# Gated recurrent layer followed by windowed attention, with layer norms

A Trainium2 kernel in Tile, and a series of changes to it. Each change is traced through the code, then its result is given.

The kernel streams weight blocks from HBM, splits each into a high and a low `F32R` part on ScalarE and VectorE, and multiplies them on TensorE into PSUM tiles of the pools `pj`, `lv` and `mm`. A `Stream` object issues the projections in sequence; between them `step` resumes side chains, which are generators whose `yield` gives a pause in ticks. For each of 16 heads, `head_chain`, `visit0`, `states` and `normed` build the decayed keys and queries, the attention blocks, the state update and the normalised output. Flags in `ready` and the tick counts fix the order in which these chains issue their instructions, and tile slots are reused once all accesses to the earlier tile are done. The `z` tiles then project the result, and a running mean and variance feed the layer norm before the attention layer.

## The inputs

The reference program's inputs, by name, type and shape:

~~~text
x_prompt: float32 [1, 256, 2048]
x_sample: float32 [8, 8, 2048]
state_hgrn: float32 [1, 8, 16, 128, 128]
cache_swa_k: float32 [1, 8, 128, 4, 64]
cache_swa_v: float32 [1, 8, 128, 4, 64]
meta_tokens: float32 [16, 2048]
hgrn_w_in: float32 [1, 2048, 8192]
hgrn_lb_logits: float32 [3, 2048]
hgrn_norm_w: float32 [1, 16, 128]
hgrn_w_out: float32 [1, 2048, 2048]
swa_w_in: float32 [1, 2048, 4608]
swa_sinks: float32 [1, 32]
swa_w_out: float32 [1, 2048, 2048]
ln_g: float32 [2, 2048]
ln_b: float32 [2, 2048]
~~~

## The kernel

This version passes the check below. Parts that the changes do not touch are left out, as marked.

~~~python
import math
from contextlib import ExitStack
import numpy as np
import concourse.bass as bass
import concourse.tile as tile
from concourse import mybir
from concourse.masks import make_identity
F32 = mybir.dt.float32
F32R = mybir.dt.float32r
U8 = mybir.dt.uint8
AF = mybir.ActivationFunctionType
ALU = mybir.AluOpType
AX = mybir.AxisListType
PSUM = bass.MemoryType.PSUM
P = 128
D = 2048
KT = D // P
NP = 272
NS = 64
T = NP + NS
TX = T + 2
TM = 16
TY = T - TM
H = 16
ALPHA = (2.0 * 2) ** 0.25
LN_EPS = 1e-5
RMS_EPS = 1e-6
KC = 4
NKC = KT // KC
BIG = 1e30
def level_masks():
    m = np.zeros((P, 5 * 96 + 384), np.float32)
    for p in range(P):
        g, s = divmod(p, 32)
        for li in range(5):
            w = 1 << li
            for blk in range(3):
                for c in range(32):
                    r = (c // (2 * w)) * 2 * w + w - 1
                    tree = r - w + 1 <= s <= r and r <= c <= r + w - 1
                    if blk < 2:
                        ok = tree
                    else:
                        if g == 3:
                            ok = False
                        elif g == 0:
                            ok = tree and s < 16 and c < 16
                        elif c % 8 == 7:
                            ok = w == 8 and s // 8 == c // 8
                        else:
                            ok = tree and w < 8 and s // 8 == c // 8
                    m[p, li * 96 + blk * 32 + c] = ok
        for blk in range(3):
            for j in range(4):
                for c in range(32):
# ... lines 56 to 59 left out
                    else:
                        ok = s <= c and g < 3 and (max(s, c) < 16 if g == 0 else s // 8 == c // 8)
                    m[p, 480 + blk * 128 + j * 32 + c] = ok
    return m
# ... lines 64 to 85 left out
class Stream:
    def __init__(self, env):
        self.e = env
        self.seq = []
        self.cseq = []
        self.i = 0
        self.nr = 0
        self.nc = 0
        self.nh = 0
        self.tick = 0
        self.side = []
    def add(self, tiles, kouter=False, last_first=True):
        if kouter:
            o = [(t, kc) for kc in range(NKC) for t in tiles]
            self.seq += o
            self.cseq += o
            return
        for t in tiles:
            self.cseq += [(t, kc) for kc in range(NKC)]
            ks = list(range(NKC))
            self.seq += [(t, kc) for kc in (ks[-1:] + ks[:-1] if last_first else ks)]
    def spawn(self, g, w=0):
        self.side.append([self.tick + w, g])
    def raw(self, n, eng=None):
        e = self.e
        while self.nr < min(n, len(self.cseq)):
            t, kc = self.cseq[self.nr]
            rk = t.get("rk", 2)
            if kc % rk == 0:
                r = t.get("pool", e.wraw).tile([P, rk * KC, P], F32, tag="raw", name=f"raw_{t['name']}_{kc}")
# ... lines 116 to 124 left out
    def conv_hi(self, n):
        e = self.e
        while self.nh < min(n, len(self.cseq)):
            t, kc = self.cseq[self.nh]
            self.raw(self.nh + 1)
            hi = t.get("cv", e.cv)(kc).tile([P, KC, P], F32R, tag="whi", name=f"whi_{t['name']}_{kc}")
            e.nc.scalar.copy(hi, t["raw", kc])
            t["hi", kc] = hi
            self.nh += 1
    def conv(self, n):
        e = self.e
        while self.nc < min(n, len(self.cseq)):
            t, kc = self.cseq[self.nc]
            self.conv_hi(self.nc + 1)
            lo = t.get("cv", e.cv)(kc).tile([P, KC, P], F32R, tag="wlo", name=f"wlo_{t['name']}_{kc}")
            hi = t.pop(("hi", kc))
            e.nc.vector.tensor_tensor(lo, t.pop(("raw", kc)), hi.bitcast(F32), op=ALU.subtract)
            t["hl", kc] = (hi, lo)
            self.nc += 1
    def add_rows(self, t):
        self.cseq += [(t, k) for k in range(KT)]
        self.seq += [(t, k) for k in range(KT)]
    def step(self):
        self.tick += 1
        ran = 0
        for ent in list(self.side):
            if ent[0] <= self.tick and ran < 2:
                w = next(ent[1], None)
                ran += w != 0
# ... lines 154 to 157 left out
    def drain(self):
        while self.side:
            self.step()
    def run(self):
        e = self.e
        nc = e.nc
        while self.i < len(self.seq):
# ... lines 165 to 169 left out
            if t.get("rows"):
                while ("hl", kc) not in t:
                    self.conv(self.nc + 1)
                t["rows"](t, kc)
                self.i += 1
                continue
            if "ps" not in t:
                bank, tag = t.get("bank", (e.pj, "pj"))
                t["ps"] = bank.tile([P, 512], F32, tag=tag, name=f"pj_{t['name']}")
                t["done"] = 0
            n0, n = t["t0"], t["n"]
            ps = t["ps"][:, :n]
            while ("hl", kc) not in t:
                self.conv(self.nc + 1)
            hi, lo = t.pop(("hl", kc))
# ... lines 185 to 201 left out
def hybrid_trunk(tc, x_prompt, x_sample, state_hgrn, cache_k, cache_v, meta, w_in0, lb_logits, norm_w, w_out0,
# ... lines 203 to 209 left out
    with es:
        es.enter_context(tc.manual_schedule())
        pool = lambda name, bufs=1, **kw: es.enter_context(tc.tile_pool(name=name, bufs=bufs, **kw))
        cp = pool("const")
        xps = ExitStack()
        xp = xps.enter_context(tc.tile_pool(name="xhl", bufs=1, side="right"))
# ... lines 216 to 218 left out
        e.pj = pool("pj", 3, space=PSUM)
        lv = pool("lv", 2, space=PSUM)
        mm = pool("mm", 3, space=PSUM)
        def ct(name, shape, dt=F32):
            return cp.tile(shape, dt, tag=name, name=name)
        def pm(name):
            return mm.tile([P, 512], F32, tag="mm", name=name)
        xh = [xp.tile([P, TX], F32R, tag=f"xh{k}", name=f"xh{k}") for k in range(KT)]
        xl = [xp.tile([P, TX], F32R, tag=f"xl{k}", name=f"xl{k}") for k in range(KT)]
# ... lines 228 to 234 left out
        def split(hi, lo, src):
            nc.scalar.copy(hi, src)
            nc.vector.tensor_tensor(lo, src, hi.bitcast(F32), op=ALU.subtract)
        oes = ExitStack()
        oh, ol = [], []
        def open_oh():
            op0 = oes.enter_context(tc.tile_pool(name="ohl0", bufs=1, side="right"))
            oh.extend(op0.tile([P, T], F32R, tag=f"oh{k}", name=f"oh{k}") for k in range(KT))
            ol.extend(op0.tile([P, T], F32R, tag=f"ol{k}", name=f"ol{k}") for k in range(KT))
        hes = ExitStack()
        hp1 = hes.enter_context(tc.tile_pool(name="hg1", bufs=1))
        hp = hes.enter_context(tc.tile_pool(name="hg2", bufs=2))
        xes = ExitStack()
        xin = xes.enter_context(tc.tile_pool(name="xin", bufs=1, side="right"))
        wst = xes.enter_context(tc.tile_pool(name="wst", bufs=9, side="right"))
        def tile_of(name, col, w, hi, lo, epi, t0=0, n=T):
            return {"name": name, "col": col, "w": w, "xh": hi, "xl": lo, "epi": epi, "t0": t0, "n": n}
        xc = {}
        def load_x(c0, parts=1):
            t = xin.tile([P, 3, 4 * P], F32, tag=f"xin{c0}", name=f"xin{c0}")
# ... lines 255 to 264 left out
        def busy(n):
            for _ in range(n):
                nc.tensor.matmul(pw[:, 0:128], ones, ones, start=True, stop=True)
# ... lines 268 to 281 left out
        mkf = hp1.tile([P, 1024], F32, tag="vm", name="mkf")
        cst = ct("cst", [P, 8])
        pw = pm("pw")
        busy(8)
        ready = {}
        hd = {}
        one = {}
        for nm, w in (("f", 384), ("qp", 384), ("iT", 384), ("at", 3 * 132), ("a32", 96), ("sq0", 288),
                      ("sq1", 288), ("qi0", 177), ("qi1", 177), ("w64", 72)):
            one[nm] = hp1.tile([P, w], F32, tag=nm, name=nm)
            nc.gpsimd.memset(one[nm], 1.0 if nm == "w64" else 0.0)
        kx, qx = ([], []), ([], [])
        for par in range(2):
            for q in range(1, 4):
                for l, nm, w in ((kx, "kx", 384), (qx, "qx", 384)):
                    l[par].append(hp1.tile([P, w], F32, tag=f"{nm}{q}_{par}", name=f"{nm}{q}_{par}"))
                    nc.gpsimd.memset(l[par][-1], 0.0)
        K2 = hp1.tile([P, P], F32, tag="K2", name="K2")
# ... lines 300 to 308 left out
        def prologue():
# ... lines 310 to 339 left out
            e.DC = 7
            while st.nc < 12:
                yield 0
            xes.close()
# ... lines 344 to 346 left out
        def padded(dst, src, func):
            func(dst[:, 0:272], src[:, 0:272])
            func(dst[:, 288:352], src[:, 272:336])
        def head_state(h):
            if h not in hd:
                hd[h] = dict(one, sq=one[f"sq{h % 2}"], qi=one[f"qi{h % 2}"])
            return hd[h]
        def epi_f(h):
            def epi(ps):
# ... lines 356 to 358 left out
                kr = hp.tile([P, 384], F32, tag="kr", name=f"kr{h}")
                d["kr"] = kr
                def chain():
                    yield 2
                    nc.vector.tensor_scalar(f, f, oml[:, h:h + 1], lb[:, h:h + 1], op0=ALU.mult, op1=ALU.add)
                    nc.vector.tensor_scalar(kr, f, -1.0, 1.0, op0=ALU.mult, op1=ALU.add)
                st.spawn(chain())
            return epi
        def epi_q(h):
            def epi(ps):
                d = head_state(h)
                padded(d["qp"], ps, lambda o, i: nc.scalar.copy(o, i))
                st.spawn(head_chain(h))
            return epi
        def epi_i(h):
            def epi(ps):
                d = head_state(h)
                padded(d["iT"], ps, lambda o, i: nc.scalar.copy(o, i))
                ready["i", h] = True
            return epi
        def epi_g(h):
            def epi(ps):
                d = head_state(h)
                sg = hp.tile([P, T], F32, tag="sg", name=f"sg{h}", bufs=3)
                nc.scalar.activation(sg, ps, AF.Sigmoid)
                d["sg"] = sg
                def chain():
                    yield 2
                    nc.vector.tensor_tensor(sg, sg, ps, op=ALU.mult)
                    ready["g", h] = True
                st.spawn(chain())
            return epi
        def halves(t, o, m, n, second=False, b0=0):
            v = t[:, o:o + n].rearrange("p (b two m) -> p b two m", two=2, m=m)
            return v[:, b0:, 1 if second else 0, :]
        def update(k, q, m, tot, n, k2=None, q2=None, nq=None):
            nb = n // (2 * m)
            tt = tot[:, 0:2 * nb].rearrange("p (b two) -> p b two", two=2)
            b0 = nb // 2 if nq else 0
            if k2 is not None:
                nc.scalar.copy(halves(k2, 0, m, n, True), halves(k, 0, m, n, True))
            nc.vector.tensor_tensor(halves(k if k2 is None else k2, 0, m, n), halves(k, 0, m, n),
                                    tt[:, :, 1:2].to_broadcast([P, nb, m]), op=ALU.mult)
            if q2 is not None and not nq:
                nc.scalar.copy(halves(q2, m - 1, m, n, True), halves(q, m - 1, m, n, True))
            nc.vector.tensor_tensor(halves(q if q2 is None else q2, m - 1, m, n, b0=b0),
                                    halves(q, m - 1, m, n, b0=b0),
                                    tt[:, b0:, 0:1].to_broadcast([P, nb - b0, m]), op=ALU.mult)
        def total(h, m, tot, n):
            nb = n // (2 * m)
            o = hp.tile([P, nb], F32, tag=f"tot{2 * m}", name=f"tot{h}_{2 * m}")
            tt = tot[:, 0:2 * nb].rearrange("p (b two) -> p b two", two=2)
            nc.vector.tensor_tensor(o, tt[:, :, 0], tt[:, :, 1], op=ALU.mult)
            return o
        def visit0(h, pa=None):
            if pa is not None:
                for li in range(4):
                    level(hd[h], pa, 96 * li, li)
            if 1 <= h <= H:
                wide_levels(h - 1)
            if h >= 2:
                output(h - 2)
            if 1 <= h <= H:
                d = hd[h - 1]
                d["pk"], d["pv"] = pm(f"pk{h - 1}"), pm(f"pv{h - 1}")
                for j in range(3):
                    nc.tensor.transpose(d["pk"][:, j * P:(j + 1) * P],
                                        (d["kr"] if j < 2 else d["kk"][3])[:, j * P:(j + 1) * P], ident)
                for j in range(3):
                    nc.tensor.transpose(d["pv"][:, j * P:(j + 1) * P], d["iT"][:, j * P:(j + 1) * P], ident)
            if h >= 2:
                st.spawn(normed(h - 2), 1)
        def due(h):
            return all(n < 0 or n >= H or (nm, n) in ready
                       for nm, n in (("i", h - 1), ("b", h - 1), ("at", h - 2), ("S", h - 2)))
        def level(d, pl, o, li, wide=True):
            k, q = d["kk"][min(li, 3)], d["qq"][min(li, 3)]
            for blk in range(3):
                for j in range(4 if blk < 2 else 3 if wide else 1):
                    c = blk * 128 + j * 32
                    nc.tensor.matmul(pl[32 * j:32 * j + 32, o + blk * 32:o + blk * 32 + 32], k[:, c:c + 32],
                                     q[:, c:c + 32], start=True, stop=True, tile_position=(0, 32 * j),
                                     skip_group_check=True)
        def wide_levels(h):
            d = hd[h]
            kk, qq = d["kk"], d["qq"]
            pb = d["pb"] = lv.tile([P, 512], F32, tag="lv", name=f"lv{h}_b")
# ... lines 446 to 457 left out
        def output(h):
            d = hd[h]
            s0, sq, qi, S, V = d["s0"], d["sq"], d["qi"], d["S"], d["V"]
            at = d["at"].rearrange("p (b w) -> p b w", b=3)
            po = d["po"] = pm(f"po{h}")
            for s in range(3):
                for j in range(4):
                    b = 3 * (j - 1) + s
                    if j == 0 or b == 8:
                        if j and s == 2 or j == 0 and s == 0:
                            c = 128 if j else 145
                            nc.tensor.matmul(po[32 * j:32 * j + 32, 256:384], qi[:, c:c + 32], S[:, 1, :],
                                             start=j == 0, stop=False, tile_position=(0, 32 * j),
                                             skip_group_check=True)
                        continue
                    nc.tensor.matmul(po[32 * j:32 * j + 32, 256:384], sq[:, 32 * b:32 * b + 32], s0[:, b, :],
                                     start=s == 0, stop=False, tile_position=(0, 32 * j), skip_group_check=True)
            for j, c in enumerate((0, 32, 56, 80)):
                nc.tensor.matmul(po[32 * j:32 * j + 32, 256:384], at[:, 2, c:c + 32], V[:, 2, :],
                                 start=False, stop=True, tile_position=(0, 32 * j), skip_group_check=True)
            nc.tensor.matmul(po[:, 128:256], at[:, 1, 0:128], V[:, 1, :], start=True, stop=False,
                             skip_group_check=True)
            nc.tensor.matmul(po[:, 128:256], qi[:, 0:128], S[:, 0, :], start=False, stop=True, skip_group_check=True)
            nc.tensor.matmul(po[:, 0:128], at[:, 0, 0:128], V[:, 0, :], start=True, stop=True, skip_group_check=True)
        def pick(d, pl, o, li, wide=True):
            a32 = d["a32"]
            m0 = li * 96
            r = 96 if wide else 32
            nc.vector.copy_predicated(a32[:, 0:64], mk[:, m0:m0 + 64], pl[:, o:o + 64])
            nc.vector.copy_predicated(a32[0:r, 64:96], mk[0:r, m0 + 64:m0 + 96], pl[0:r, o + 64:o + 96])
        def attended(h):
            d = hd[h]
            pb, a32 = d["pb"], d["a32"]
            at = d["at"].rearrange("p (b w) -> p b w", b=3)
            pick(d, pb, 0, 4, wide=False)
            for a in range(2):
                nc.scalar.copy(at[64 * a:64 * a + 32, 0:2, 64 * a + 32:64 * a + 64],
                               pb[64 * a:64 * a + 32, 96:160].rearrange("p (b w) -> p b w", b=2))
            nc.scalar.copy(at[0:64, 0:2, 64:128], pb[0:64, 160:288].rearrange("p (b w) -> p b w", b=2))
            for blk in range(3):
                o = 1 if blk < 2 else 0
                nc.vector.copy_predicated(
                    at[:, blk, o:o + 128].rearrange("p (j w) -> p j w", w=32),
                    mk[:, 480 + blk * 128:608 + blk * 128].rearrange("p (j w) -> p j w", w=32),
                    a32[:, blk * 32:blk * 32 + 32].unsqueeze(1).to_broadcast([P, 4, 32]))
            ready["at", h] = True
        def head_chain(h):
            d = head_state(h)
            kr, qp, qi = d["kr"], d["qp"], d["qi"]
            kk = d["kk"] = [kr] + kx[h % 2]
            qq = d["qq"] = [qp] + qx[h % 2]
            tot = {1: d["f"]}
            yield 3
# ... lines 511 to 516 left out
            fs = d["fs"] = hp.tile([P, 8], F32, tag="fs", name=f"fs{h}")
            nc.gpsimd.tensor_copy(fs, t8[:, 36:44])
            yield 4
            while not due(h):
                yield 0
            pa = lv.tile([P, 512], F32, tag="lv", name=f"lv{h}_a")
# ... lines 523 to 532 left out
            tot[16] = hp.tile([P, 17], F32, tag="tot16", name=f"tot{h}_16")
            t8v = t8[:, 0:34].rearrange("p (b two) -> p b two", two=2)
            nc.vector.tensor_tensor(tot[16], t8v[:, :, 0], t8v[:, :, 1], op=ALU.mult)
            s0 = d["s0"] = hp.tile([P, 8, P], F32, tag="s0", name=f"s0_{h}")
# ... lines 537 to 554 left out
            t128 = d["t128"] = hp.tile([P, 2], F32, tag="t128", name=f"t128_{h}")
# ... lines 556 to 563 left out
            nc.scalar.copy(qi[:, 0:64], qq[2][:, 127:191])
            ready["b", h] = True
            if h < H - 1:
                return
            yield 2
            while not due(H):
                yield 0
            yield 2
            visit0(H)
            yield 1
            attended(h)
            st.spawn(states(h), 1)
            while not due(H + 1):
                yield 0
            yield 3
            visit0(H + 1)
        def states(h):
            d = hd[h]
            pk, pv, fs, s0 = d["pk"], d["pv"], d["fs"], d["s0"]
            quick = h >= H - 2
            V = d["V"] = hp1.tile([P, 3, P], F32, tag="V", name=f"V{h}")
            K = hp1.tile([P, 2, P], F32, tag="K", name=f"K{h}")
            nc.scalar.copy(V.rearrange("p j v -> p (j v)"), pv[:, 0:384])
            nc.scalar.copy(K.rearrange("p j v -> p (j v)"), pk[:, 0:256])
            nc.scalar.copy(K2[0:16, :], pk[0:16, 256:384])
            Ks = hp1.tile([96, 2, P], F32R, tag="Ks", name=f"Ks{h}")
            Vs = hp1.tile([96, 2, P], F32R, tag="Vs", name=f"Vs{h}")
            yield 2 if quick else 4
            while h and ("ns", h - 1) not in ready:
                yield 0
            vm = hp1.tile([P, 8, P], F32R, tag="vm", name=f"vm{h}")
            for u in range(2):
                r = slice(32 + 32 * u, 64 + 32 * u)
                for t, src, again, low in ((Ks, pk, 64, 32), (Vs, pv, 32, 64)):
                    nc.scalar.copy(t[0:32, u, :], src[r, 256:384])
                    nc.scalar.copy(t[again:again + 32, u, :], src[r, 256:384])
                    nc.vector.tensor_tensor(t[low:low + 32, u, :], src[r, 256:384], t[0:32, u, :].bitcast(F32),
                                            op=ALU.subtract)
                nc.gpsimd.tensor_tensor(vm[0:96, 4 * u:4 * u + 4, :],
                                        Vs[:, u, :].bitcast(F32).unsqueeze(1).to_broadcast([96, 4, P]),
                                        cst[0:96, 0:4].unsqueeze(2).to_broadcast([96, 4, P]), op=ALU.mult)
                yield (8 if quick else 9) if u else (3 if quick else 4)
            psp = pm(f"psp{h}")
            for j, (a, v) in enumerate(((K[:, 0, :], V[:, 0, :]), (K[:, 1, :], V[:, 1, :]), (K2, V[:, 2, :]))):
                nc.tensor.matmul(psp[:, j * P:(j + 1) * P], a, v, start=True, stop=True, skip_group_check=True)
            pss = []
            for u in range(2):
                pss.append(pm(f"pss{h}_{u}"))
                nc.tensor.matmul(pss[u], Ks[:, u, :], vm[0:96, 4 * u:4 * u + 4, :].rearrange("p b v -> p (b v)"),
                                 start=True, stop=True)
            yield 1
            S = d["S"] = hp1.tile([P, 2, P], F32, tag="S", name=f"S{h}")
            nc.scalar.copy(S[:, 0, :], psp[:, 0:P])
            nc.vector.scalar_tensor_tensor(S[:, 1, :], S[:, 0, :], d["t128"][:, 0:1], psp[:, P:2 * P], op0=ALU.mult,
                                           op1=ALU.add)
            sp = hp1.tile([P, P], F32, tag="sp", name=f"sp{h}")
            nc.vector.scalar_tensor_tensor(sp, S[:, 1, :], d["t16"], psp[:, 2 * P:3 * P], op0=ALU.mult, op1=ALU.add)
            ready["S", h] = True
            nc.sync.dma_start(st_p[0, 0, h], sp)
            ns = hp1.tile([P, 8, P], F32, tag="vm", name=f"ns{h}")
            nc.gpsimd.tensor_tensor(ns, s0, fs.unsqueeze(2).to_broadcast([P, 8, P]), op=ALU.mult)
            yield 3 if quick else 6
            for u in range(2):
                nu = ns[:, 4 * u:4 * u + 4, :].rearrange("p b v -> p (b v)")
                nc.vector.tensor_tensor(nu, nu, pss[u], op=ALU.add)
            nc.sync.dma_start(st_s[0, :, h].rearrange("b k v -> k b v"), ns)
            ready["ns", h] = True
        def normed(h):
            d = hd[h]
            po = d["po"]
            ss = hp.tile([P, 4], F32, tag="ss", name=f"ss{h}")
            osc = hp1.tile([P, 3, P], F32, tag="osc", name=f"osc{h}")
            for j in range(3):
                nc.scalar.activation(osc[:, j, :], po[:, j * P:(j + 1) * P], AF.Square, accum_out=ss[:, j:j + 1])
            nc.vector.tensor_scalar(ss[:, 0:3], ss[:, 0:3], 1.0 / 128, RMS_EPS, op0=ALU.mult, op1=ALU.add)
            nc.gpsimd.tensor_tensor(ss[:, 0:3], ss[:, 0:3], mhalf[:, 0:3], op=ALU.pow)
            yield 4
            nc.vector.tensor_tensor(osc, po[:, 0:384].rearrange("p (j v) -> p j v", j=3),
                                    ss[:, 0:3].unsqueeze(2).to_broadcast([P, 3, P]), op=ALU.mult)
            yield 3
            pt = pm(f"pt{h}")
            for j in range(3):
                nc.tensor.transpose(pt[:, j * P:(j + 1) * P], osc[:, j, :], ident)
            yield 1
            og = hp1.tile([P, T], F32, tag="og", name=f"og{h}")
            sg = d["sg"]
            for o, i, n in ((0, 1, 255), (255, 368, 1), (256, 256, 16), (320, 352, 16)):
                nc.vector.scalar_tensor_tensor(og[:, o:o + n], pt[:, i:i + n], nw[:, h:h + 1], sg[:, o:o + n],
                                               op0=ALU.mult, op1=ALU.mult)
            nc.vector.scalar_tensor_tensor(
                og[:, 272:320].rearrange("p (j w) -> p j w", w=24),
                pt[:, 288:352].rearrange("p (j w) -> p j w", w=32)[:, :, 0:24], nw[:, h:h + 1],
                sg[:, 272:320].rearrange("p (j w) -> p j w", w=24), op0=ALU.mult, op1=ALU.mult)
            split(oh[h], ol[h], og)
# ... lines 658 to 661 left out
        first = [tiles[nm, 0] for nm in "fqgi"]
        first[3]["bank"] = lv, "lv"
        for t in first:
            t["rk"] = 1
            t["pool"] = wst
        st.add(first, kouter=True)
        st.add([tiles[nm, h] for h in range(1, H) for nm in "fqgi"])
        st.raw(1, nc.scalar)
# ... lines 670 to 679 left out
        trans_x(1, lv.tile([P, 512], F32, tag="lv", name="xT1"))
# ... lines 681 to 683 left out
        def before(kc):
            if not started:
                started.append(1)
                st.spawn(prologue())
# ... lines 688 to 692 left out
        def epi_z(j):
            def epi(ps):
                if "z2" not in zst:
                    st.drain()
                    hes.close()
                    zp = zes.enter_context(tc.tile_pool(name="z", bufs=1))
                    zst["z2"] = zes.enter_context(tc.tile_pool(name="z2", bufs=2))
                    for nm in ("mean", "m2"):
                        zst[nm] = zp.tile([P, T], F32, tag=nm, name=nm)
                st.spawn(z_chain(j, ps))
            return epi
        def z_chain(j, ps):
            z = zst["z2"].tile([P, T], F32, tag="z", name=f"z{j}")
            zg = zst["z2"].tile([P, TX], F32, tag="zg", name=f"zg{j}")
            mean, m2 = zst["mean"], zst["m2"]
            yield 1 + 4 * j if j < 4 else 1
            nc.vector.scalar_tensor_tensor(z, xh[j][:, 0:T].bitcast(F32), ALPHA, ps, op0=ALU.mult, op1=ALU.add)
            nc.vector.scalar_tensor_tensor(z, xl[j][:, 0:T].bitcast(F32), ALPHA, z, op0=ALU.mult, op1=ALU.add)
            nc.scalar.activation(zg[:, 0:T], z, AF.Copy, scale=lng[0][:, j:j + 1])
# ... lines 712 to 717 left out
            else:
                dl = zst["z2"].tile([P, T], F32, tag="dl", name=f"dl{j}")
                nc.vector.tensor_tensor(dl, z, mean, op=ALU.subtract)
                nc.vector.scalar_tensor_tensor(mean, dl, 1.0 / (j + 1), mean, op0=ALU.mult, op1=ALU.add)
                nc.scalar.activation(dl, dl, AF.Square, scale=math.sqrt(j / (j + 1.0)))
            nc.vector.tensor_tensor(xl[j], zg, xh[j].bitcast(F32), op=ALU.subtract)
            if j > 0:
                yield 1
                (nc.gpsimd if j < KT - 1 else nc.vector).tensor_tensor(m2, m2, dl, op=ALU.add)
            if j == KT - 1:
                yield from ln_stats()
        zt = [tile_of(f"z{j}", j * P, w_out0[0], oh, ol, epi_z(j)) for j in range(KT)]
        zt[3]["bank"] = lv, "lv"
        st.add(zt[:4], kouter=True)
        st.add(zt[4:])
        def ln_stats():
            mean, m2 = zst["mean"], zst["m2"]
            yield 6
            ps = pm("ln_mean")
            nc.tensor.matmul(ps[:, :T], ones, mean, start=True, stop=True)
            yield 1
            nc.vector.tensor_scalar(nmb, ps[:, :T], -1.0 / P, None, op0=ALU.mult)
            dev = zst["z2"].tile([P, T], F32, tag="dl", name="dev")
            nc.vector.tensor_tensor(dev, mean, nmb, op=ALU.add)
            nc.scalar.activation(dev, dev, AF.Square, scale=4.0)
            nc.vector.tensor_tensor(m2, m2, dev, op=ALU.add)
            yield 4
            pv = pm("ln_var")
            blks = ((0, 128), (128, 128), (256, 80))
            for j, (o, n) in enumerate(blks):
                nc.tensor.matmul(pv[0:n, j:j + 1], m2[:, o:o + n], ones[:, 0:1], start=True, stop=True,
                                 skip_group_check=True)
            rs = ct("ln_rs", [P, 3])
            nc.vector.memset(rs, 1.0)
            for j, (o, n) in enumerate(blks):
                nc.vector.tensor_scalar(rs[0:n, j:j + 1], pv[0:n, j:j + 1], 1.0 / D, LN_EPS, op0=ALU.mult,
                                        op1=ALU.add)
            nc.gpsimd.tensor_tensor(rs, rs, mhalf[:, 0:3], op=ALU.pow)
            dgs = []
            for j, (o, n) in enumerate(blks):
                dgs.append(zst["z2"].tile([P, P], F32, tag=f"dg{j}", name=f"dg{j}", bufs=1))
                nc.vector.tensor_scalar(dgs[j], ident, rs[:, j:j + 1], None, op0=ALU.mult)
            yield 5
            pb = pm("ln_rbc")
            for j, (o, n) in enumerate(blks):
                nc.tensor.matmul(pb[:, o:o + n], ones[0:n, :], dgs[j][0:n, 0:n], start=True, stop=True,
                                 skip_group_check=True)
            yield 1
            nc.scalar.copy(rbc, pb[:, :T])
        def unfold(dst, ps, n0, n, name, eng=None):
            gb = L["un"].tile([P, 2], F32, tag="gb", name=f"gb_{name}")
            u = L["un"].tile([P, T], F32, tag="un", name=f"un_{name}")
# ... lines 770 to 782 left out
        L = {"att": 0, "ngate": 0, "nq": 0}
        def open_l1():
            lp = res.enter_context(tc.tile_pool(name="l1", bufs=1, side="right"))
            L["gp"] = res.enter_context(tc.tile_pool(name="l1g", bufs=6, side="right"))
            L["un"] = res.enter_context(tc.tile_pool(name="un", bufs=2, side="right"))
            L["oT"] = lp.tile([P, KT, TY], F32, tag="oT", name="oT")
            ap1 = aes.enter_context(tc.tile_pool(name="a1", bufs=1))
            L["a1"] = ap1
            L["ap"] = aes.enter_context(tc.tile_pool(name="a2", bufs=2))
            L["cst"] = ap1.tile([P, 1056], F32, tag="masks", name="masks")
            nc.gpsimd.dma_start(L["cst"], consts[:, 8:1064])
            for nm, shape in (("vm1", [P, 256]), ("vm2", [P, 256]), ("vm0", [P, 2, 256]), ("vs", [P, 2, 256]),
                              ("km2", [P, 256]), ("ks", [NS, 256]),
                              ("sk", [P, 32]), ("sks", [P, 8])):
                L[nm] = ap1.tile(shape, F32, tag=nm, name=nm)
            for q in range(2):
                L["t2", q] = ap1.tile([P, 384], F32, tag=f"t2_{q}", name=f"t2_{q}")
# ... lines 800 to 803 left out
            for q in range(4):
                for nm in ("kzh", "kzl"):
                    L[nm, q] = ap1.tile([P, NP + 16], F32R, tag=f"{nm}{q}", name=f"{nm}{q}")
                L["knz", q] = ap1.tile([P, NS], F32, tag=f"knz{q}", name=f"knz{q}")
                L["qs", q] = ap1.tile([P, 8, 4, 8], F32, tag=f"qs{q}", name=f"qs{q}")
            for q in range(2):
                L["kzs", q] = ap1.tile([P, 4, P], F32, tag=f"kzs{q}", name=f"kzs{q}")
        def epi_k(i):
            def epi(ps):
# ... lines 813 to 817 left out
                kT = L["ap"].tile([P, T], F32, tag="kT", name=f"kT{i}")
                ksw = L["ap"].tile([P, T], F32, tag="ksw", name=f"ksw{i}")
# ... lines 820 to 827 left out
                    def spread(src, u, half):
                        q, r = 2 * i + u, slice(64 * half, 64 * half + 64)
                        for o, k, n in ((0, 0, NP),) if half else ((0, 16, 128), (128, 0, 16), (144, 144, 128)):
                            split(L["kzh", q][r, o:o + n], L["kzl", q][r, o:o + n], src[r, k:k + n])
                        nc.gpsimd.tensor_copy(L["knz", q][r, :], src[r, NP:T])
# ... lines 833 to 845 left out
        def out_cache(dp, ds, cache, a, b):
            nc.sync.dma_start(dp[0, 0].rearrange("s h d -> s (h d)"), a)
            nc.sync.dma_start(ds[0, :, 0:120].rearrange("b s h d -> b (s h d)"),
                              cache[0, :, 8:128].rearrange("b s h d -> b (s h d)"))
            for bb in range(8):
                nc.sync.dma_start(ds[0, bb, 120:128].rearrange("s h d -> s (h d)"), b[8 * bb:8 * bb + 8, :])
        def epi_v(i):
            def epi(ps):
                vT = L["ap"].tile([P, T], F32, tag="kT", name=f"vT{i}")
                def chain():
                    yield from unfold(vT, ps, 0, T, f"v{i}")
                    v0 = L["ap"].tile([P, 4, 16], F32, tag="v0", name=f"v0_{i}", bufs=1)
# ... lines 858 to 865 left out
                    v2 = L["ap"].tile([P, P], F32, tag="v2", name=f"v2_{i}", bufs=1)
# ... lines 867 to 882 left out
        def epi_qq(j):
            def epi(ps):
                L["att"] = 1
                st.spawn(query_chain(j, ps))
            return epi
        def softmax(stat, parts, sink):
# ... lines 889 to 894 left out
            for c, pt in enumerate(parts):
                nc.scalar.activation(pt, pt, AF.Exp, bias=nmx[:, c:c + 1], accum_out=rsum[:, c:c + 1])
            nc.scalar.activation(sks, sks, AF.Exp)
            yield 3
# ... lines 899 to 903 left out
        def query_chain(j, pq):
            q = j // 4
            ap = L["ap"]
            qf = ap.tile([P, TY], F32, tag="qf", name=f"qf{j}")
            yield from unfold(qf, pq, TM, TY, f"q{j}")
            qh = ap.tile([P, 256], F32R, tag="qh", name=f"qh{j}", bufs=2)
            ql = ap.tile([P, 256], F32R, tag="ql", name=f"ql{j}", bufs=2)
# ... lines 911 to 931 left out
        def visit(n, qq=None):
            ap = L["ap"]
            todo = plan.get(n, {})
            while 0 < n <= KT and ("p", n - 1) not in L:
                yield 0
            while "trans" in todo and ("sp",) + todo["trans"] not in L:
                yield 0
            if n < KT:
                qh, ql = qq
                kh, kl = L["kzh", n // 4], L["kzl", n // 4]
                pa = [lv.tile([P, 512], F32, tag="lv", name=f"s{c}{n}") for c in "ab"]
# ... lines 943 to 966 left out
            for kind in ("keys", "trans"):
                if kind in todo:
                    q, u = todo[kind]
                    px = e.pj.tile([P, 512], F32, tag="pj", name=f"{'ck' if kind == 'keys' else 'st'}{q}_{u}")
# ... lines 971 to 975 left out
                    else:
                        for i in range(3):
                            nc.tensor.transpose(px[:, 128 * i:128 * i + 128],
                                                L["sp", q, u][:, 128 * i:128 * i + 128], ident)
            po = None
            j2 = n - 2
            if j2 >= 0:
                po = pm(f"ao{j2}")
            if 0 <= j2 < KT:
                vs = slice(64 * (j2 // 4), 64 * (j2 // 4) + 64)
                t1, t2 = L["t1", j2], L["t2", j2 % 2]
                for v in ("vm1", "vm2", "vm0"):
                    for h in range(2):
                        o, w, l, t = {"vm1": (0, 256, L[v], t1[:, 256 * h:256 * h + 256]),
                                      "vm2": (128, 128, L[v], t2[:, 128 * h:128 * h + 128]),
                                      "vm0": (0, 128, L["vm0"][:, h], t2[:, 256:384])}[v]
                        nc.tensor.matmul(po[halves2[h], o:o + w], l[:, vs], t, start=v == "vm1", stop=v != "vm1",
                                         tile_position=(0, 64 * h), skip_group_check=True)
            if "out" in todo:
# ... lines 995 to 997 left out
                for h in range(2):
                    nc.tensor.matmul(po[halves2[h], 256:384], L["vs"][:, h, vs], ts[:, 128:256], start=True,
                                     stop=False, tile_position=(0, 64 * h), skip_group_check=True)
                for i in range(4):
                    for h in range(2):
                        c = 256 * h + 32 * i
                        nc.tensor.matmul(po[halves2[h], 256 + 32 * i:288 + 32 * i], cv[:, i, :], ts[:, c:c + 32],
                                         start=False, stop=i == 3, tile_position=(0, 64 * h), skip_group_check=True)
            yield 1
# ... lines 1007 to 1009 left out
            if 0 <= j < KT:
                t1 = ap.tile([P, 512], F32, tag="t1", name=f"t1_{j}")
# ... lines 1012 to 1019 left out
            if 0 <= j2 < KT:
                nc.scalar.copy(L["oT"][:, j2, 0:256], po[:, 0:256])
            if "trans" in todo:
                ts = ap.tile([P, 384], F32, tag="ts", name=f"ts{n}", bufs=1)
                L["ts"] = ts
                nc.scalar.copy(ts, px[:, 0:384])
            if "out" in todo:
                yield 2
                q, u = todo["out"]
                nc.vector.tensor_copy(
                    L["oT"][:, 4 * q:4 * q + 4, 256 + 32 * u:288 + 32 * u].rearrange("p j (b t) -> p j b t", t=8),
                    po[:, 256:384].rearrange("p (b j t) -> p j b t", j=4, t=8))
            if "load" in todo:
                yield 1 if "out" in todo else 3
                q, u = todo["load"]
                cd = ap.tile([P, 4, 2, 64], F32, tag="cd", name=f"cd{q}_{u}")
# ... lines 1036 to 1038 left out
                cv = ap.tile([P, 4, 64], F32, tag="cv", name=f"cv{q}_{u}")
# ... lines 1040 to 1044 left out
        def softmax_chain(n, pa):
            ap = L["ap"]
            sm = ap.tile([P, 1088], F32, tag="sm", name=f"sm{n}")
            stat = ap.tile([P, 16], F32, tag="stat", name=f"stat{n}")
# ... lines 1049 to 1056 left out
            sink4 = ap.tile([P, 2, 2], F32, tag="sink4", name=f"sink4_{n}")
# ... lines 1058 to 1061 left out
        def sample_scores(q, u):
            ap = L["ap"]
            knz, qs = L["knz", q], L["qs", q]
            ps = [lv.tile([P, 512], F32, tag="lv", name=f"ss{c}{q}_{u}") for c in "ab"]
# ... lines 1066 to 1074 left out
            sm = ap.tile([P, 384], F32, tag="sms", name=f"sms{q}_{u}")
            stat = ap.tile([P, 16], F32, tag="stats", name=f"stats{q}_{u}")
# ... lines 1077 to 1081 left out
            def rest():
                yield from softmax(stat, [sm[:, 192 * h:192 * h + 192] for h in range(2)],
                                   L["sks"][:, 2 * q:2 * q + 2])
                L["sp", q, u] = sm
            st.spawn(rest())
        def epi_gg(j):
            def epi(ps):
                g = L["gp"].tile([P, TY], F32, tag="g", name=f"g1_{j}")
                def chain():
# ... lines 1091 to 1093 left out
                    if "oh1" not in L:
                        aes.close()
                        op1 = les.enter_context(tc.tile_pool(name="ohl1", bufs=1))
                        L["gs"] = res.enter_context(tc.tile_pool(name="gs", bufs=2, side="right"))
                        L["oh1"] = [op1.tile([P, 384], F32R, tag=f"ph{k}", name=f"ph{k}") for k in range(KT)]
                        L["ol1"] = [op1.tile([P, TY], F32R, tag=f"pl{k}", name=f"pl{k}") for k in range(KT)]
                    sg = L["gs"].tile([P, TY], F32, tag="gsig", name=f"gsig{j}")
# ... lines 1101 to 1115 left out
        Y = {"n": 0}
        LT = KT - 4
        def residuals(tiles, pause):
            for j in tiles:
# ... lines 1120 to 1123 left out
                r = Y["p1"].tile([P, 384 if late else TY], F32, tag="resl" if late else "res", name=f"res{j}")
# ... lines 1125 to 1136 left out
        def opening():
# ... lines 1138 to 1140 left out
            yp = yes.enter_context(tc.tile_pool(name="y", bufs=1))
            Y["p2"] = yes.enter_context(tc.tile_pool(name="y2", bufs=3))
            for nm, shape in (("bn", [P, 3, LT, 6]), ("ag", [P, 3, 15]), ("mv", [P, 3, 2]), ("nm", [P, 3]),
                              ("rs", [P, 3]), ("nr", [P, 1]), ("zs", [P, D // 2]), ("z", [P, 2, D])):
                Y[nm] = yp.tile(shape, F32, tag=f"y{nm}", name=f"y{nm}")
# ... lines 1146 to 1165 left out
            Y["cv"] = yes.enter_context(tc.tile_pool(name="wcx", bufs=6, side="right"))
            yl = yes.enter_context(tc.tile_pool(name="ygb", bufs=1, side="right"))
            for nm, src in (("g", ln_g), ("b", ln_b)):
                t = Y[nm] = yl.tile([P, D], F32, tag=f"y{nm}", name=f"y{nm}")
# ... lines 1170 to 1173 left out
                t = Y[nm + "s"] = yl.tile([P, D // 2], F32, tag=f"y{nm}s", name=f"y{nm}s")
# ... lines 1175 to 1180 left out
        def epi_y(j):
            def epi(ps):
                while "z" not in Y:
                    st.step()
                def chain():
                    yield 1 + 4 * j if j < 3 else 1
                    z = Y["p2"].tile([P, 3 * P], F32, tag="z1", name=f"z1_{j}")
# ... lines 1188 to 1215 left out
        def block(t, k, b):
            hi, lo = (x.rearrange("p k c -> p (k c)") for x in t["hl", k])
            oh, ol = L["oh1"][k], L["ol1"][k]
            cs = slice(128 * b, 128 * b + 128)
            pairs = [(oh, lo), (oh, hi)] if b == 2 else [(oh, lo), (ol, hi), (oh, hi)]
            for i, (x, w) in enumerate(pairs):
                nc.tensor.matmul(t["ps", b], x[:, cs], w, start=k == 0 and i == 0,
                                 stop=k == KT - 1 and i == len(pairs) - 1)
                if i != 1:
                    st.step()
        def rows(t, k):
            if k == 0:
                for b, (pool_, tag) in enumerate(((lv, "lv"), (lv, "lv"), (mm, "mm"))):
                    t["ps", b] = pool_.tile([P, 512], F32, tag=tag, name=f"yr{b}")
# ... lines 1230 to 1242 left out
        def moments(b, n):
            mv, rs, nm = Y["mv"][:, b, :], Y["rs"][:, b:b + 1], Y["nm"][:, b:b + 1]
            nc.vector.bn_aggr(mv, Y["ag"][:, b, 0:n])
            nc.gpsimd.tensor_tensor(rs, mv[:, 1:2], mhalf[:, 0:1], op=ALU.pow)
            nc.vector.tensor_scalar(nm, mv[:, 0:1], -1.0, None, op0=ALU.mult)
            return rs, nm
        def centred(z, g, nm):
            nc.vector.scalar_tensor_tensor(z, z, nm, g, op0=ALU.add, op1=ALU.mult)
        def scaled(z, b, rs):
            nc.vector.scalar_tensor_tensor(z, z, rs, b, op0=ALU.mult, op1=ALU.add)
# ... lines 1253 to 1305 left out
        def before_y(kc):
            while not gated:
                st.step()
            if "p1" not in Y:
                Y["p1"] = yes.enter_context(tc.tile_pool(name="y1", bufs=4))
                st.spawn(residuals(range(LT), 0))
                st.spawn(residuals(range(LT, KT), 14))
                st.spawn(opening())
            for t in yt:
                t["xh"], t["xl"] = gated["xh"], gated["xl"]
# ... lines 1316 to 1322 left out
_INS = ['x_prompt', 'x_sample', 'state_hgrn', 'cache_swa_k', 'cache_swa_v', 'meta_tokens', 'hgrn_w_in',
        'hgrn_lb_logits', 'hgrn_norm_w', 'hgrn_w_out', 'swa_w_in', 'swa_sinks', 'swa_w_out', 'ln_g', 'ln_b']
_OUTS = [((1, 256, 2048), 'float32'), ((8, 8, 2048), 'float32'), ((1, 1, 16, 128, 128), 'float32'),
         ((1, 8, 16, 128, 128), 'float32'), ((1, 1, 128, 4, 64), 'float32'), ((1, 1, 128, 4, 64), 'float32'),
         ((1, 8, 128, 4, 64), 'float32'), ((1, 8, 128, 4, 64), 'float32')]
def _sink_rows(s):
    p = np.arange(P)
    cols = [8 * (c // 2) + 2 * ((p // 8) % 4) + c % 2 for c in range(8)]
    return np.ascontiguousarray(s[0][np.stack(cols, 1)])
def kernel(**inputs):
# ... lines 1333 to 1338 left out
    for name, a in vals:
        arrays[f"in_{name}_dram"] = a
        args.append(nc.dram_tensor(f"in_{name}_dram", a.shape, mybir.dt.from_np(a.dtype), kind="ExternalInput").ap())
    for i, (shape, dtype) in enumerate(_OUTS):
        dt = mybir.dt.from_np(np.dtype(dtype))
        args.append(nc.dram_tensor(f"out_{i}_dram", shape, dt, kind="ExternalOutput").ap())
# ... lines 1345 to 1349 left out
~~~

## The check

Each version is built for the chip and then run in the instruction-level simulator with its race detector on. The run must end, and the outputs must be finite and agree with the reference within bounds. A version can fail by a data race (a PSUM bank conflict among them), a semaphore race, a deadlock, NaN or inf, wrong values, a read of memory that it has not written, or a refusal by the build. The simulator fills memory that was never written with NaN and refuses most reads of bytes that still belong to an earlier tile. Tile gives a tile its slot at its first write; tiles of one tag take their slots in the order in which the code first writes them, while other ready work may be reordered; a deadlock over slots is found when the kernel is built.

## Change 1, to the kernel above

This one passes the check and is taken as given; a later change starts from it.

~~~diff
--- before.py
+++ after.py
@@ -286,7 +286,7 @@
         ready = {}
         hd = {}
         one = {}
-        for nm, w in (("f", 384), ("qp", 384), ("iT", 384), ("at", 3 * 132), ("a32", 96), ("sq0", 288),
+        for nm, w in (("f", 384), ("qp", 448), ("iT", 384), ("at", 3 * 132), ("a32", 96), ("sq0", 288),
                       ("sq1", 288), ("qi0", 177), ("qi1", 177), ("w64", 72)):
             one[nm] = hp1.tile([P, w], F32, tag=nm, name=nm)
             nc.gpsimd.memset(one[nm], 1.0 if nm == "w64" else 0.0)
@@ -568,14 +568,13 @@
             yield 2
             while not due(H):
                 yield 0
-            yield 2
             visit0(H)
             yield 1
             attended(h)
             st.spawn(states(h), 1)
             while not due(H + 1):
                 yield 0
-            yield 3
+            yield 1
             visit0(H + 1)
         def states(h):
             d = hd[h]
@@ -602,7 +601,7 @@
                 nc.gpsimd.tensor_tensor(vm[0:96, 4 * u:4 * u + 4, :],
                                         Vs[:, u, :].bitcast(F32).unsqueeze(1).to_broadcast([96, 4, P]),
                                         cst[0:96, 0:4].unsqueeze(2).to_broadcast([96, 4, P]), op=ALU.mult)
-                yield (8 if quick else 9) if u else (3 if quick else 4)
+                yield (6 if quick else 9) if u else (2 if quick else 4)
             psp = pm(f"psp{h}")
             for j, (a, v) in enumerate(((K[:, 0, :], V[:, 0, :]), (K[:, 1, :], V[:, 1, :]), (K2, V[:, 2, :]))):
                 nc.tensor.matmul(psp[:, j * P:(j + 1) * P], a, v, start=True, stop=True, skip_group_check=True)
@@ -705,7 +704,7 @@
             z = zst["z2"].tile([P, T], F32, tag="z", name=f"z{j}")
             zg = zst["z2"].tile([P, TX], F32, tag="zg", name=f"zg{j}")
             mean, m2 = zst["mean"], zst["m2"]
-            yield 1 + 4 * j if j < 4 else 1
+            yield 1 + 6 * j if j < 3 else 1
             nc.vector.scalar_tensor_tensor(z, xh[j][:, 0:T].bitcast(F32), ALPHA, ps, op0=ALU.mult, op1=ALU.add)
             nc.vector.scalar_tensor_tensor(z, xl[j][:, 0:T].bitcast(F32), ALPHA, z, op0=ALU.mult, op1=ALU.add)
             nc.scalar.activation(zg[:, 0:T], z, AF.Copy, scale=lng[0][:, j:j + 1])
@@ -727,9 +726,8 @@
             if j == KT - 1:
                 yield from ln_stats()
         zt = [tile_of(f"z{j}", j * P, w_out0[0], oh, ol, epi_z(j)) for j in range(KT)]
-        zt[3]["bank"] = lv, "lv"
-        st.add(zt[:4], kouter=True)
-        st.add(zt[4:])
+        st.add(zt[:3], kouter=True)
+        st.add(zt[3:])
         def ln_stats():
             mean, m2 = zst["mean"], zst["m2"]
             yield 6
~~~

## Change 2, on top of change 1

This one passes the check and is taken as given; some later changes start from it.

~~~diff
--- before.py
+++ after.py
@@ -286,7 +286,7 @@
         ready = {}
         hd = {}
         one = {}
-        for nm, w in (("f", 384), ("qp", 448), ("iT", 384), ("at", 3 * 132), ("a32", 96), ("sq0", 288),
+        for nm, w in (("f", 384), ("qp", 384), ("iT", 384), ("at", 3 * 132), ("a32", 96), ("sq0", 288),
                       ("sq1", 288), ("qi0", 177), ("qi1", 177), ("w64", 72)):
             one[nm] = hp1.tile([P, w], F32, tag=nm, name=nm)
             nc.gpsimd.memset(one[nm], 1.0 if nm == "w64" else 0.0)
@@ -587,11 +587,9 @@
             nc.scalar.copy(K2[0:16, :], pk[0:16, 256:384])
             Ks = hp1.tile([96, 2, P], F32R, tag="Ks", name=f"Ks{h}")
             Vs = hp1.tile([96, 2, P], F32R, tag="Vs", name=f"Vs{h}")
-            yield 2 if quick else 4
-            while h and ("ns", h - 1) not in ready:
-                yield 0
             vm = hp1.tile([P, 8, P], F32R, tag="vm", name=f"vm{h}")
             for u in range(2):
+                yield 2 if quick else 4
                 r = slice(32 + 32 * u, 64 + 32 * u)
                 for t, src, again, low in ((Ks, pk, 64, 32), (Vs, pv, 32, 64)):
                     nc.scalar.copy(t[0:32, u, :], src[r, 256:384])
@@ -601,7 +599,7 @@
                 nc.gpsimd.tensor_tensor(vm[0:96, 4 * u:4 * u + 4, :],
                                         Vs[:, u, :].bitcast(F32).unsqueeze(1).to_broadcast([96, 4, P]),
                                         cst[0:96, 0:4].unsqueeze(2).to_broadcast([96, 4, P]), op=ALU.mult)
-                yield (6 if quick else 9) if u else (2 if quick else 4)
+            yield 6 if quick else 9
             psp = pm(f"psp{h}")
             for j, (a, v) in enumerate(((K[:, 0, :], V[:, 0, :]), (K[:, 1, :], V[:, 1, :]), (K2, V[:, 2, :]))):
                 nc.tensor.matmul(psp[:, j * P:(j + 1) * P], a, v, start=True, stop=True, skip_group_check=True)
@@ -626,7 +624,6 @@
                 nu = ns[:, 4 * u:4 * u + 4, :].rearrange("p b v -> p (b v)")
                 nc.vector.tensor_tensor(nu, nu, pss[u], op=ALU.add)
             nc.sync.dma_start(st_s[0, :, h].rearrange("b k v -> k b v"), ns)
-            ready["ns", h] = True
         def normed(h):
             d = hd[h]
             po = d["po"]
~~~

## Change 3, to the kernel above

~~~diff
--- before.py
+++ after.py
@@ -565,7 +565,6 @@
             ready["b", h] = True
             if h < H - 1:
                 return
-            yield 2
             while not due(H):
                 yield 0
             yield 2
~~~

The change removes the `yield 2` that the last head's `head_chain` makes before it polls `due(H)`; the `yield 2` after the poll stays. Two things are to be checked: whether `visit0(H)` finds `mm` slots for `po`, `pk` and `pv` whose earlier tiles have been read, and whether `ns` of head `H - 2` is finished before `states(H - 1)` first writes `vm` in the shared slot.

`mm` has 3 slots, which `states(14)` fills with `psp14` and the two `pss14` tiles. The reads of `psp14` are issued before `ready["S", 14]`. Head 14 is quick, so the additions that read `pss14` follow 3 ticks after the flag. `due(H)` needs this flag and the kept `yield 2` follows it, so `visit0(H)` comes 2 or more ticks after it. There `po14` takes the slot of `psp14`, while `pk15` and `pv15` need those of `pss14`.

The first readers of `pk15` and `pv15` are in `states(15)`, which starts two ticks after the visit, one for `yield 1` and one for the spawn. That is tick 4 or later; the additions are due at tick 3, and `states(14)` was spawned first, so `step` resumes it before `states(15)`. `attended` reads `pb` and `normed(14)` reads `po14`, both requested before `pk15`. The additions therefore free both slots; the removed pause is in none of these counts.

`ns14` and `vm15` share tag `vm` in `hp1`, with one slot. `states(15)` polls `("ns", h - 1)` before it requests `vm`, and that flag is set after the additions and the store of `ns14`. The write of `vm15` therefore follows every access to `ns14`.

Verdict: it passes the check.

Result: the version passed the check.

## Change 4, on top of change 2

~~~diff
--- before.py
+++ after.py
@@ -599,7 +599,7 @@
                 nc.gpsimd.tensor_tensor(vm[0:96, 4 * u:4 * u + 4, :],
                                         Vs[:, u, :].bitcast(F32).unsqueeze(1).to_broadcast([96, 4, P]),
                                         cst[0:96, 0:4].unsqueeze(2).to_broadcast([96, 4, P]), op=ALU.mult)
-            yield 6 if quick else 9
+                yield (6 if quick else 9) if u else (2 if quick else 4)
             psp = pm(f"psp{h}")
             for j, (a, v) in enumerate(((K[:, 0, :], V[:, 0, :]), (K[:, 1, :], V[:, 1, :]), (K2, V[:, 2, :]))):
                 nc.tensor.matmul(psp[:, j * P:(j + 1) * P], a, v, start=True, stop=True, skip_group_check=True)
@@ -619,7 +619,7 @@
             nc.sync.dma_start(st_p[0, 0, h], sp)
             ns = hp1.tile([P, 8, P], F32, tag="vm", name=f"ns{h}")
             nc.gpsimd.tensor_tensor(ns, s0, fs.unsqueeze(2).to_broadcast([P, 8, P]), op=ALU.mult)
-            yield 3 if quick else 6
+            yield 6
             for u in range(2):
                 nu = ns[:, 4 * u:4 * u + 4, :].rearrange("p b v -> p (b v)")
                 nc.vector.tensor_tensor(nu, nu, pss[u], op=ALU.add)
~~~

The change moves the pause after the loop over `u` in `states` into the loop, so that each pass ends with one, and makes the pause after the `ns` product 6 for every head. Two things are to be checked: whether `ns` of one head is finished before the next head's `vm` is first written in the `vm` slot, and whether both `pss` tiles are read before later `mm` tiles need their slots.

`ns14` and `vm15` share tag `vm` of `hp1`, one slot. Let `ready["S", 14]` be set at tick t; the additions into `ns14` now come at t+6. `head_chain(15)` sets `ready["b", 15]` before it polls `due(H)`, and the poll it waits in ends one tick after the `S` flag, with no pause before `visit0(H)`. `attended` follows at t+2, `states(15)` at t+3, and its loop body after `yield 2` at t+5. The write of `vm15` thus stands ahead of the additions in code order, but it needs `Vs` of head 15, hence `pv15`, so the PSUM slots decide first.

`mm` has 3 slots. At t they hold `psp14`, already read, and two unread `pss14` tiles. In `visit0(H)` `po14` takes the first, and `pk15` waits for a `pss14` slot. Those are freed by the additions on VectorE at t+6. Ahead of them in that queue are the subtractions of t+5, which read `pk15`. The Trainium skill's PSUM page calls this queue strict FIFO. `pk15` waits for the additions, the additions for the subtractions, and the subtractions for `pk15`. ScalarE stands at the copy from `pv15`, so the weight conversions behind it free no `raw` slot either.

Verdict: it deadlocks.

Result: the version deadlocked.

~~~text
DeadlockException: Deadlock detected!
Tile raw_z3_2_8381 (needed by I-8382, InstDMACopy from kernel.py::121) is waiting for a slot of tag 'raw' of pool 'wraw' (bufs=4); all of that tag's slots are held by raw_z0_2_8039, raw_z1_2_8063, raw_z2_2_8087, raw_z3_0_8308.
Tile pk15_8436 (needed by I-8438, InstMatmult from kernel.py::425) is waiting for a slot of tag 'mm' of pool 'mm' (bufs=3); all of that tag's slots are held by po14_8418, pss14_0_8377, pss14_1_8379.
If the tiles on a line above must be live at the same time, raise bufs= for their tag or give some of them another tag.
  line 1340, in kernel: with tile.TileContext(nc) as tc:
~~~

## Change 5, on top of change 2

~~~diff
--- before.py
+++ after.py
@@ -619,7 +619,7 @@
             nc.sync.dma_start(st_p[0, 0, h], sp)
             ns = hp1.tile([P, 8, P], F32, tag="vm", name=f"ns{h}")
             nc.gpsimd.tensor_tensor(ns, s0, fs.unsqueeze(2).to_broadcast([P, 8, P]), op=ALU.mult)
-            yield 3 if quick else 6
+            yield 6
             for u in range(2):
                 nu = ns[:, 4 * u:4 * u + 4, :].rearrange("p b v -> p (b v)")
                 nc.vector.tensor_tensor(nu, nu, pss[u], op=ALU.add)
~~~

The change makes the pause in `states` between the `ns` product and the additions of `pss` 6 for every head, where quick heads had 3. Two things are to be checked: whether both `pss` tiles are read before `visit0` needs their `mm` slots, and whether the additions to `ns` and its store are issued before the next head's `vm` is first written in the shared slot.

`mm` has 3 slots, held by `psp14`, `pss14_0` and `pss14_1` when `states(14)` sets `ready["S", 14]` at tick t. Only `psp14` has been read; the additions that read the other two now come at t+6. `head_chain(15)` sets `ready["b", 15]` before it polls `due(H)`; the poll ends one tick after the `S` flag and `visit0(H)` runs at once. `po14` takes the slot of `psp14`, and `pk15` has to wait for a `pss14` slot.

`attended` comes at t+2 and `states(15)` at t+3, where ScalarE is given the copies from `pv15` and `pk15`. After `yield 2`, at t+5, VectorE gets the subtractions that read `pk15`, one tick before the additions. The Trainium skill's PSUM page calls the VectorE queue strict FIFO, so the additions wait for the subtractions, these for `pk15`, and `pk15` for the additions. The circle is closed, and weight conversions behind the ScalarE copies leave their `raw` slots held.

`vm15` has the one slot of tag `vm` after `ns14`, and its write at t+5 also stands before the additions. It needs `Vs` from `pv15`, so the `mm` slots stop it first.

Verdict: it deadlocks.

Result: the version deadlocked.

~~~text
DeadlockException: Deadlock detected!
Tile raw_z3_2_8448 (needed by I-8449, InstDMACopy from kernel.py::121) is waiting for a slot of tag 'raw' of pool 'wraw' (bufs=4); all of that tag's slots are held by raw_z0_2_8039, raw_z1_2_8063, raw_z2_2_8087, raw_z3_0_8315.
Tile pk15_8422 (needed by I-8424, InstMatmult from kernel.py::425) is waiting for a slot of tag 'mm' of pool 'mm' (bufs=3); all of that tag's slots are held by po14_8404, pss14_0_8366, pss14_1_8368.
If the tiles on a line above must be live at the same time, raise bufs= for their tag or give some of them another tag.
  line 1340, in kernel: with tile.TileContext(nc) as tc:
~~~
